# A change to a kernel

A Trainium2 kernel in Tile. Each change is traced through the code before it is run; then its result is given, and at the end why.

## The inputs

From the reference program:

~~~python
D_MODEL = 1024
BATCH = 1
SEQ = 512
DEPTH = 1
CHUNK = 64
Q_BLOCK = 128
MEM_LEN = 256
HEAD_DIM = 64
BR_W = 512
N_BRANCH = 4
A_HEADS = BR_W // (2 * HEAD_DIM)
F_HEADS = BR_W // HEAD_DIM
CONV_W = BR_W
CONV_K = 31
SC_W = BR_W
SC_K = 3
IN_COLS = 3 * BR_W + (3 * BR_W + F_HEADS) + 2 * CONV_W + 3 * SC_W
X_HEADS = 4
X_HEAD_DIM = 128
X_W = X_HEADS * X_HEAD_DIM
D_FF = 2816
FFN_K = 3
EPS = 1e-6
kernel_name = "hybrid_parallel_gated_streaming_encoder"
_drawn_inputs = setup_inputs
def setup_inputs(seed: int = 0) -> dict:
    key = jax.random.key(seed)
    ks = iter(jax.random.split(key, 48))
    L, D = DEPTH, D_MODEL
    def nrm(shape, scale):
        return jax.random.normal(next(ks), shape, jnp.float32) * scale
    def gain(shape):
        return 1.0 + nrm(shape, 0.05)
    return {
        "x": nrm((BATCH, SEQ, D), 1.0),
        "mem": nrm((BATCH, MEM_LEN, D), 1.0),
        "norm_mix_pre": gain((L, D)),
        "norm_mix_post": gain((L, D)),
        "w_in": nrm((L, D, IN_COLS), D ** -0.5),
        "b_fgt": 2.0 + nrm((L, F_HEADS), 0.1),
        "lam_q1": nrm((L, HEAD_DIM), 0.1),
        "lam_k1": nrm((L, HEAD_DIM), 0.1),
        "lam_q2": nrm((L, HEAD_DIM), 0.1),
        "lam_k2": nrm((L, HEAD_DIM), 0.1),
        "diff_norm": gain((L, 2 * HEAD_DIM)),
        "b_glu": nrm((L, 2 * CONV_W), 0.02),
        "conv_dw": nrm((L, CONV_K, CONV_W), CONV_K ** -0.5),
        "conv_dw_b": nrm((L, CONV_W), 0.02),
        "conv_ln_g": gain((L, CONV_W)),
        "conv_ln_b": nrm((L, CONV_W), 0.02),
        "sc_w": nrm((L, SC_K, SC_W), SC_K ** -0.5),
        "w_branch": nrm((L, N_BRANCH, BR_W, D), BR_W ** -0.5),
        "w_gate": nrm((L, D, N_BRANCH * D), D ** -0.5),
        "b_gate": nrm((L, N_BRANCH * D), 0.02),
        "w_out": nrm((L, D, D), D ** -0.5),
        "norm_x_pre": gain((L, D)),
        "norm_x_post": gain((L, D)),
        "norm_mem": gain((L, D)),
        "w_xq": nrm((L, D, X_W), D ** -0.5),
        "w_xkv": nrm((L, D, 2 * X_W), D ** -0.5),
        "w_xo": nrm((L, X_W, D), X_W ** -0.5),
        "norm_ffn_pre": gain((L, D)),
        "norm_ffn_post": gain((L, D)),
        "w_up": nrm((L, D, 2 * D_FF), D ** -0.5),
        "ffn_dw": nrm((L, FFN_K, 2 * D_FF), FFN_K ** -0.5),
        "ffn_dw_b": nrm((L, 2 * D_FF), 0.02),
        "w_down": nrm((L, D_FF, D), D_FF ** -0.5),
    }
def setup_inputs(seed=0):
    import zlib
    import numpy as np
    out = dict(_drawn_inputs(seed))
    spreads = {}
    factors = {'b_fgt': 40.664,
     'lam_q1': 200.0,
     'lam_k2': 200.0,
     'b_glu': 7.569,
     'conv_dw_b': 4.499,
     'conv_ln_g': 2.99,
     'conv_ln_b': 8.0,
     'b_gate': 8.0,
     'ffn_dw_b': 4.171,
     'diff_norm': 3.879,
     'lam_k1': 8.0}
    for name, (base, spread) in spreads.items():
        noise = np.random.default_rng([zlib.crc32(name.encode()), seed]).standard_normal(out[name].shape)
        drawn = base * np.exp(spread * noise) if base else spread * noise
        out[name] = __import__('jax').numpy.asarray(drawn.astype(out[name].dtype))
    for name, factor in factors.items():
        out[name] = (out[name] * factor).astype(out[name].dtype)
    return out
~~~

## The kernel

This version passes the check below. Parts that the changes do not touch are left out, as marked.

~~~python
import math
from collections import deque
from contextlib import ExitStack
from types import SimpleNamespace
import concourse.bass as bass
import concourse.tile as tile
from concourse import mybir
from concourse._compat import with_exitstack
F32 = mybir.dt.float32
F32R = mybir.dt.float32r
AF = mybir.ActivationFunctionType
ALU = mybir.AluOpType
# ... lines 13 to 18 left out
NT = S // P
NK = D // P
BR = 512
HD = 64
# ... lines 23 to 32 left out
O_AQ, O_AK, O_AV, O_FQ, O_FK, O_FV, O_FG = 0, 512, 1024, 1536, 2048, 2560, 3072
# ... lines 34 to 38 left out
    def add(self, gen, name):
        self.queue.append([name, gen, 0.0])
# ... lines 41 to 66 left out
def hybrid_layer(ctx: ExitStack, tc: tile.TileContext, a: dict, out: bass.AP):
    nc = tc.nc
    V, A, G, PE, SP = nc.vector, nc.scalar, nc.gpsimd, nc.tensor, nc.sync
    gp = ctx.enter_context(tc.tile_pool(name="g", bufs=1))
    psum = ctx.enter_context(tc.tile_pool(name="ps", bufs=4, space=PSUM))
    dram = ctx.enter_context(tc.tile_pool(name="dr", bufs=1, space=DRAM))
    turn_of = SimpleNamespace(n=0, shared=True, lows=deque(maxlen=3))
    def bank(tag=None):
        if tag is None:
            turn_of.n += 1
            tag = "av" if turn_of.shared and turn_of.n % 2 else "mm"
        return psum.tile([P, 512], F32, tag=tag, name=f"ps_{tag}", bufs=2)
    def share(shared):
        return None, None, lambda: vars(turn_of).update(n=1, shared=shared)
# ... lines 81 to 93 left out
    ht_tiles = [gp.tile([P, NK, S], F32R, tag=n, name=n) for n in ("hth", "htl")]
# ... lines 95 to 115 left out
    def split(ps, hi, lo, scale=None):
        if scale is None:
            A.copy(hi, ps)
            V.tensor_tensor(lo, ps, hi.bitcast(F32), ALU.subtract)
        else:
            A.activation(hi, ps, AF.Copy if isinstance(scale, float) else AF.Identity, scale=scale)
            V.scalar_tensor_tensor(lo, ps, scale, hi.bitcast(F32), ALU.mult, ALU.subtract)
    def same(ins):
        return ins
    def load_raw(src, shape, order=same, more=False):
# ... lines 126 to 133 left out
            raw = gp.tile([P, WB], F32, tag="wr", name="wr", bufs=2)
        t = raw[:, :n]
        order(SP.dma_start(t.rearrange("p (k c) -> p k c", k=shape[1]) if len(shape) == 3 else t, src))
        return raw, shape
    def split_apart(raw):
        hi, lo = weights_tile("wh"), weights_tile("wl")
        for a, b in ((0, P), (P, NK * P)):
            c = HALF_SHIFT if a else 0
            A.copy(hi[:, a + c:b + c], raw[:, a:b])
            V.tensor_tensor(lo[:, a + HALF_SHIFT:b + HALF_SHIFT], raw[:, a:b], hi[:, a + c:b + c].bitcast(F32),
                            ALU.subtract)
        return FirstApart(hi), lo[:, HALF_SHIFT:HALF_SHIFT + NK * P].rearrange("p (k c) -> p k c", k=NK)
    def split_weights(raw, shape, low=V, order=same, shift=0):
# ... lines 147 to 156 left out
        turn_of.lows.append(low.tensor_tensor(lo, raw[:, :n], hi.bitcast(F32), ALU.subtract).ins)
        return view(hi), view(lo)
    def load_weights(src, shape, low=V, order=same, shift=0, more=False):
        return split_weights(*load_raw(src, shape, more=more), low, order, shift)
# ... lines 161 to 185 left out
    def matmul(ps, lhs, rhs, start, stop, more=False):
        PE.matmul(ps, lhs, rhs, start=start, stop=stop, skip_group_check=more)
        bg.clock += max(int(math.prod(rhs.shape[1:])), 256) * 0.00042
    def transpose(ps, x, n=P):
# ... lines 190 to 195 left out
    def channel_major(ps, w, act, sl=slice(0, S)):
# ... lines 197 to 202 left out
    def by_pass(ps, w, act, sl):
        hi, lo = w
        nk = hi.shape[1]
        for h in range(2):
            ks = range(h * nk // 2, (h + 1) * nk // 2)
            for i, (w_p, x_p) in enumerate(((hi, act[0]), (lo, act[0]), (hi, act[1]))):
                for k in ks:
                    matmul(ps[:, sl], w_p[:, k, :], x_p[:, k, sl], i == k == 0, i == 2 and k == nk - 1)
    def rstd_of(pool, parts, n=1, late=False):
# ... lines 212 to 214 left out
        for i, part in enumerate(parts[1:], 2):
# ... lines 216 to 218 left out
    def normed(pool, x_t, gain, y_t, ends=None):
# ... lines 220 to 223 left out
        for i, g in enumerate(gain):
# ... lines 225 to 241 left out
        return (gp.tile([P, NK, S], F32R, tag="hth", name="hth"),
                gp.tile([P, NK, S], F32R, tag="htl", name="htl"))
    ht = new_ht()
    tc.swap_default_side()
    m1 = tc.tile_pool(name="m1", bufs=1)
# ... lines 247 to 297 left out
    for i, plan in enumerate(plans):
        r_t = m1p.tile([P, P], F32, tag="fbias" if i == 2 else "ck", name=f"rows{i}", bufs=2)
        n = 0
        for name, src, cnt in plan:
            tc.keep_in_program_order(SP.dma_start(r_t[n:n + cnt, :], src))
# ... lines 303 to 327 left out
    wa = [m1p.tile([P, 6 * S], F32R, tag="qk", name="wa", bufs=2)[:, HALF_SHIFT:HALF_SHIFT + 4 * S].rearrange(
        "p (a b) -> p a b", a=4) for _ in range(2)]
# ... lines 330 to 333 left out
    def low_a(i, h):
        keep(G.tensor_tensor(wa[i][:, 2 + h], raw_a[i][:, h], wa[i][:, h].bitcast(F32), ALU.subtract))
# ... lines 336 to 340 left out
        ps = turned[t, half] = bank("av" if half else "tr")
# ... lines 342 to 346 left out
        keep(A.copy(place(t, half, 0), turned[t, half].rearrange("p (k c) -> p k c", k=4)))
    def low(t, half):
        keep(V.tensor_tensor(place(t, half, 1), turned[t, half].rearrange("p (k c) -> p k c", k=4),
                             place(t, half, 0).bitcast(F32), ALU.subtract))
    def first_half(i, p, w, banks):
        for k in range(4):
            for c in range(2):
                keep(PE.matmul(banks[c][:, :S // 2], w[p == 1][:, k, c * P:(c + 1) * P],
                               ht[p == 2][:, i * 4 + k, :S // 2],
                               start=(i, p, k) == (0, 0, 0), stop=(i, p, k) == (1, 2, 3)))
    gained(0, 0)
    turn(0, 0)
    high_a(0, 0)
    low_a(0, 0)
    high(0, 0)
    busy(128)
    gained(1, 0)
    turn(1, 0)
    high(1, 0)
    high_a(0, 1)
    low_a(0, 1)
    gained(0, 1)
    gained(1, 1)
    turn(0, 1)
    first_half(0, 0, w_a[0], glu)
    low(0, 0)
    low(1, 0)
    high(0, 1)
    high_a(1, 0)
    low_a(1, 0)
    turn(1, 1)
    high_a(1, 1)
    low_a(1, 1)
    high(1, 1)
    low(0, 1)
    low(1, 1)
    first_half(0, 1, w_a[0], glu)
    first_half(0, 2, w_a[0], glu)
    for p in range(3):
        first_half(1, p, w_a[1], glu)
    casts = []
    w_g = [split_weights(*raw, V, lambda ins: casts.append(keep(ins)), HALF_SHIFT) for raw in raw_g]
    glu.extend(bank("av") for _ in range(2))
    for i in range(2):
        for p in range(3):
            first_half(i, p, w_g[i], glu[2:])
            if p == 2 - 2 * i:
                with tc.issue_after(casts[-1].ins):
                    y_t = normed(m1p, xs[:, 2 + i], gain, m1p.tile([P, D], F32, tag="ptl", name="nt", bufs=2))
                to_channels(y_t, ht, 2 + i)
    def pc(name, j=0, n=1):
        i, base = where[name]
        return par[i][:, base + j:base + j + n]
    def to_columns():
        ps = bank("tr")
        for i, (r_t, n) in enumerate(rows):
            transpose(ps[:, i * P:i * P + n], r_t[:n, :], n)
        for i, (_, n) in enumerate(rows):
            t = gp.tile([P, P], F32, name=f"par{i}")
            A.copy(t[:, :n], ps[:, i * P:i * P + n])
            par.append(t)
    def scaled(name, n, factor):
        t = small[f"s_{name}"]
        V.tensor_scalar(t, pc(name, 0, n), factor, None, ALU.mult)
        return t
    half = {}
    def finish_init():
        to_columns()
        half["glu"] = scaled("b_glu", 8, 0.5)
        half["gate"] = scaled("b_gate", 32, 0.5)
        half["ln_g"] = scaled("ln_g", 4, 0.5)
        half["ln_b"] = scaled("ln_b", 4, 0.5)
        half["dn"] = scaled("dn", 1, 1.0 - LAMBDA_INIT)
    lam, bfg = small["lam"], small["bfg"]
    class Sums:
        def __init__(self, w, pairs, tile, queue, name):
            self.w, self.tile, self.queue, self.held = w, tile, queue, {}
            self.pairs, self.dram = pairs, dram.tile([pairs * P, 2 * D], F32, name=name)
        def load(self, q):
            if q < self.pairs:
# ... lines 427 to 438 stand in the diff
        def parts(self, phase, job, q):
            rows = [slice((2 * q + i) * P, (2 * q + i + 1) * P) for i in range(2)]
            t2, t1, n4, t3 = (self.dram[q * P:(q + 1) * P, i * S:(i + 1) * S] for i in range(4))
            return {(0, 0): (self.w[rows[0], :S], t2), (0, 1): (t1, t3), (1, 0): (self.w[rows[1], :],),
                    (1, 1): (n4,)}[phase, job]
    def load_parts(raw, parts):
        c = 0
        for x in parts:
            SP.dma_start(raw[:, c:c + x.shape[1]], x)
            c += x.shape[1]
    def activation_sums(x, z, eng):
        eng.tensor_tensor(x[:, 2], x[:, 1], z[:, 1], ALU.add)
        eng.tensor_tensor(x[:, 3], x[:, 0], x[:, 1], ALU.subtract)
        eng.tensor_tensor(x[:, 1], x[:, 2], x[:, 0], ALU.subtract)
        eng.tensor_tensor(z[:, 2], z[:, 0], x[:, 1], ALU.subtract)
    SEVEN = {(0, 0): (("M1", 0), ("M6", 1)), (0, 1): (("M5", 2), ("M7", 3)),
             (1, 0): (("M2", 0), ("M3", 2)), (1, 1): (("M4", 1),)}
    def seven_banks(phase):
        names = (("M2", "sc"), ("M3", "tr"), ("M4", "mm")) if phase else (("M1", "sc"), ("M6", "tr"), ("M5", "mm"),
                                                                         ("M7", "av"))
        return {name: [bank(tag) for _ in range(2)] for name, tag in names}
    def y8(dtype=F32R):
        return m2p.tile([P, 4, S], dtype, tag="y8", name="y8", bufs=2)
    def y8b(dtype=F32R):
        return m2bp.tile([P, 4, S], dtype, tag="y8b", name="y8b", bufs=2)
    acc = [m2p.tile([P, S], F32, tag=f"acc{m}", name=f"acc{m}") for m in range(NK)]
    y = {}
    def taps(dst, src, w, n):
        for k in range(n - 1):
            s = n - 1 - k
            ins = V.scalar_tensor_tensor(dst[:, s:], src[:, :S - s], w(k), dst[:, s:], ALU.mult, ALU.add)
        return ins
    conv_u, conv_y = y8(F32), y8(F32)
    def c_jobs():
        st = {}
        def done(j, part, ps):
            if part == 0:
                st[j] = e4()
                A.activation(st[j][:, 0], ps, AF.Identity, bias=half["glu"][:, j:j + 1], scale=0.5)
                return
            e = st.pop(j)
            A.activation(e[:, 1], ps, AF.Tanh, bias=half["glu"][:, 4 + j:5 + j], scale=0.5)
            V.scalar_tensor_tensor(conv_u[:, j], e[:, 1], 1.0, e[:, 0], ALU.add, ALU.mult)
            bg.add(conv_task(j), "conv")
        def body_second(hi, lo):
            finish_init()
            for j in range(2):
                for part in range(2):
                    ps = glu[part * 2 + j]
                    for i in range(2):
                        w = (w_g if part else w_a)[i]
                        for k in range(4):
                            sl, kk = slice(S // 2, S), i * 4 + k
                            c = slice(j * P, (j + 1) * P)
                            mm3(ps[:, sl], w[0][:, k, c], w[1][:, k, c], ht[0][:, kk, sl], ht[1][:, kk, sl],
                                kk == 0, kk == NK - 1)
                    done(j, part, ps)
        yield w_g[0], None, body_second
        for j in range(2, 4):
            for part in range(2):
                def body(hi, lo, j=j, part=part):
                    ps = bank()
                    channel_major(ps, (hi, lo), ht)
                    done(j, part, ps)
                yield *cols(w_in, (O_CG if part else O_CA) + j * P), body, V, keep if j == 2 else same
    def lam_task():
        keep(G.dma_start(bfg, a["b_fgt"][0].partition_broadcast(P)))
        e = e4()
        vec = e[:, 0, :6 * HD].rearrange("p (i c) -> p i c", i=6)
        for i in range(2):
            G.dma_start(vec[:, i, :], a[f"lam_q{i + 1}"][0].partition_broadcast(P))
            G.dma_start(vec[:, 2 + i, :], a[f"lam_k{i + 1}"][0].partition_broadcast(P))
        V.tensor_tensor(vec[:, 4:6], vec[:, 0:2], vec[:, 2:4], ALU.mult)
        prods = e[:, 1, 0:2]
        V.tensor_reduce(prods, vec[:, 4:6], AX.X, ALU.add)
        A.activation(prods, prods, AF.Exp)
        V.tensor_tensor(lam, prods[:, 0:1], prods[:, 1:2], ALU.subtract)
        V.tensor_scalar(lam, lam, LAMBDA_INIT, None, ALU.add)
        yield 0.5, 0.0
    conv_ends = []
    qk_ends = {}
    def conv_task(j):
        n = 31
        dst, src = conv_y[:, j], conv_u[:, j]
        with tc.issue_after(conv_ends[j - 2]) if j > 1 else ExitStack():
            V.tensor_scalar(dst, src, pc("conv_dw", 30 * 4 + j), pc("conv_b", j), ALU.mult, ALU.add)
        yield 0.5, 0.0
        for k in range(n - 1):
            s = n - 1 - k
            ins = V.scalar_tensor_tensor(dst[:, s:], src[:, :S - s], pc("conv_dw", k * 4 + j), dst[:, s:],
# ... lines 529 to 532 left out
    def squares(dst, src, n):
        V.transpose(dst.rearrange("p (b n c) -> p n b c", b=4, c=32), src.rearrange("p (n b c) -> p n b c", b=4, c=32))
    def turn(dst, src, n, between, name, blocks_first=False):
        t = dram.tile([P, n * P], F32, name=name)
        if blocks_first:
            V.transpose(between, src)
        else:
            squares(between, src, n)
# ... lines 541 to 544 left out
        for b in range(4):
            G.dma_start(dst[b * 32:b * 32 + 32].rearrange("r (i x) -> r i x", i=4), form[b])
        yield 0.0, 5.0
    def conv_norm_task():
        xn = m1p.tile([P, 6, S], F32, tag="qk", name="xn", bufs=2)
# ... lines 550 to 565 left out
        for t in range(NT):
# ... lines 567 to 571 left out
            V.tensor_scalar(tokens[:, t], tokens[:, t], mv[:, 0:1], r, ALU.subtract, ALU.mult)
# ... lines 573 to 588 left out
        for j in range(4):
            after = ((O_AQ, 0), (O_AK, 0), (O_AQ, 1), (O_AK, 1))[j]
            while after not in qk_ends:
# ... lines 592 to 594 left out
            with tc.issue_after(qk_ends[after][0]):
# ... lines 596 to 625 left out
    def v_jobs(c0, dst):
        st = {}
        for kb in range(4):
            def body(hi, lo, kb=kb):
                if kb == 0:
                    st["ps"] = [bank() for _ in range(NT)]
                if kb == 3:
                    v = m1p.tile([P, 2, NT, BR], F32R, tag="v", name="v")
                    dst.append((v[:, 0], v[:, 1]))
                for t in range(NT):
# ... lines 636 to 640 left out
                    if kb == 3:
                        split(st["ps"][t], dst[0][0][:, t], dst[0][1][:, t])
            yield *cols(w_in, c0, BR, kb * 2, 2), body
    def qk_jobs(cq, ck, j, then, tag=None):
        st = {}
        rows = (slice(0, HD), slice(HD, P))
        def body_q(hi, lo):
            qk = st["qk"] = m1p.tile([P, 6, S], F32R, tag="qk", name="qk", bufs=2)
            for c, r in enumerate(rows):
# ... lines 650 to 652 left out
            for c, r in enumerate(rows):
                copy = A.copy(qk[r, c], ps[r])
                low = V.tensor_tensor(qk[rows[1 - c], c], ps[r], qk[r, c].bitcast(F32), ALU.subtract)
            qk_ends[cq, j] = copy.ins, low.ins
        def body_k(hi, lo):
# ... lines 658 to 660 left out
            for c, r in enumerate(rows):
                A.copy(qk[r, 2 + c], ps[r])
                copy = A.copy(qk[rows[1 - c], 2 + c], ps[r])
                low = V.tensor_tensor(qk[r, 4 + c], ps[r], qk[r, 2 + c].bitcast(F32), ALU.subtract)
            qk_ends[ck, j] = copy.ins, low.ins
            then(qk)
# ... lines 667 to 673 left out
        ps = bank("tr")
# ... lines 675 to 678 left out
    def values(ps, terms, pt, half):
        n = 2 * half + 2
        for kt in range(n):
            q0 = P if kt == n - 1 else 0
            passes = terms(kt)
            for i, (v, p) in enumerate(passes):
# ... lines 685 to 692 left out
    def a_task(h, qk, v):
        es, pt, av = {}, None, None
        for step in range(6):
# ... lines 696 to 706 left out
            if step < 4:
# ... lines 708 to 724 left out
                V.scalar_tensor_tensor(e[:, 0, :w], e[:, 0, :w], st[:, 6:7], e[:, 1, :w], ALU.mult,
                                       ALU.subtract)
# ... lines 727 to 734 left out
        yield from turn(x, o, NT, sq, f"head_tok{h}")
# ... lines 736 to 745 left out
        yield from turn(o, x, NT, sq, f"head_chan{h}", True)
        heads_at[h] = "turned"
        while h == 3 and (O_FK, 1) not in qk_ends:
# ... lines 749 to 752 left out
        with tc.issue_after(qk_ends[O_FK, 1][0]) if h == 3 else ExitStack():
# ... lines 754 to 760 left out
    def vf_jobs(dst):
        ps, held = {}, []
        groups = ((0, 256), (256, 520))
        def products(kb, tokens):
            hi, lo = held[kb]
            for t in tokens:
                sl = slice(t * P, (t + 1) * P)
                for k in range(2):
                    kk = kb * 2 + k
                    for g, (c0, c1) in enumerate(groups):
                        mm3(ps[t, g][:, :c1 - c0], ht[0][:, kk, sl], ht[1][:, kk, sl], hi[:, k, c0:c1],
                            lo[:, k, c0:c1], kk == 0, kk == NK - 1)
        def done(t):
            for g in range(2):
                hs = slice(4 * g, 4 * g + 4)
                split(ps[t, g][:, :256].rearrange("p (h c) -> p h c", h=4), dst[0][:, t, hs, 0], dst[0][:, t, hs, 1])
            V.tensor_copy(dst[1][:, t], ps[t, 1][:, 256:264])
        for kb in range(4):
            def body(hi, lo, kb=kb):
# ... lines 780 to 787 left out
                dst.append(m1p.tile([P, NT, 8, 2, HD], F32R, tag="v", name="v"))
                dst.append(small["fz_raw"].rearrange("p (t h) -> p t h", t=NT))
# ... lines 790 to 799 left out
                forget_gates(dst[1])
            yield *cols(w_in, O_FV, BR + 8, kb * 2, 2), body
    def forget_gates(z_raw):
# ... lines 803 to 811 left out
        V.tensor_tensor(z, z, d, ALU.subtract)
        V.tensor_scalar(d, u, -1.0, None, ALU.add)
        V.tensor_tensor(d, e, d, ALU.subtract)
        V.reciprocal(u, u)
        V.tensor_tensor(d, d, u, ALU.mult)
        V.tensor_tensor(z, z, d, ALU.subtract)
# ... lines 818 to 831 left out
    def f_task(p, qk, v):
# ... lines 833 to 841 left out
        while p == 0 and ((O_FK, 1) not in qk_ends or heads_at[3] != "done"):
            yield 0.0, 0.5
        es, pts, av = {}, None, None
        for step in range(6):
# ... lines 846 to 862 left out
            if step < 4:
# ... lines 864 to 866 left out
                for j in range(2):
# ... lines 868 to 872 left out
                                    compare_op=ALU.is_ge, fill=BIG, base=0, channel_multiplier=1)
                    ps = bank("sc")
                    scores(ps, qk, j, qt * P, w)
                    with tc.issue_after(qk_ends[O_FK, 1][1]) if p + step == 0 else ExitStack():
                        V.tensor_tensor_reduce(e[:, j, :w], ps[:, :w], bias[:, :w], scale=1.0,
                                               scalar=-3.0e38, op0=ALU.add, op1=ALU.max,
                                               accum_out=st[:, j:j + 1])
                V.tensor_scalar(st[:, 2:4], st[:, 0:2], -HD ** -0.5, None, ALU.mult)
                for j in range(2):
                    A.activation(e[:, j, :w], e[:, j, :w], AF.Exp, bias=st[:, 2 + j:3 + j],
                                 scale=HD ** -0.5, accum_out=st[:, 4 + j:5 + j])
                V.reciprocal(st[:, 6:8], st[:, 4:6])
                for j in range(2):
                    V.tensor_scalar(e[:, j, :w], e[:, j, :w], st[:, 6 + j:7 + j], None, ALU.mult)
                cost += 0.6 + 0.0038 * w
            yield cost, 4.5
        if "f" not in y:
            y["f"] = (y8(), y8())
        e = e4()
        for j in range(2):
            A.copy(e[0:HD, j], av[j][HD:P])
            V.tensor_tensor(e[j * HD:(j + 1) * HD, 0], av[j][0:HD], e[0:HD, j], ALU.add)
        split(e[:, 0], y["f"][0][:, p], y["f"][1][:, p])
        yield 1.8, 0.0
    first_branch = 3
    def gate_blocks(n, key, dst=lambda m: acc[m], last=None, apart=False):
        waiting = dram.tile([NK * P, S], F32, name="gates") if apart else None
        branches = []
        def gate_tile():
            return m2p.tile([P, S], F32, tag="ge", name="ge", bufs=2)
        for m0 in range(0, NK, 2):
            st = {}
            def body_g(hi, lo, m, st=st):
                ps = bank()
                channel_major(ps, (hi, lo), ht)
                e = gate_tile()
                A.activation(e, ps, AF.Tanh, bias=half["gate"][:, n * 8 + m:n * 8 + m + 1], scale=0.5)
                if apart:
                    A.dma_start(waiting[m * P:(m + 1) * P, :], e)
                else:
                    st[m] = e
            def body_b(hi, lo, m0=m0, st=st):
                if apart:
                    for m in (m0, m0 + 1):
                        st[m] = gate_tile()
                        SP.dma_start(st[m], waiting[m * P:(m + 1) * P, :])
                for i in range(2):
                    m = m0 + i
                    ps = bank()
                    channel_major(ps, (hi[:, :, i * P:(i + 1) * P], lo[:, :, i * P:(i + 1) * P]), y[key])
                    e = st[m]
                    if n == first_branch:
                        V.scalar_tensor_tensor(acc[m], e, 1.0, ps, ALU.add, ALU.mult)
                    else:
                        V.scalar_tensor_tensor(e, e, 1.0, ps, ALU.add, ALU.mult)
                        V.tensor_tensor(dst(m), acc[m], e, ALU.add)
                    if last is not None:
                        last(m)
            for i in range(2):
                yield *cols(w_gate, n * D + (m0 + i) * P), lambda hi, lo, m=m0 + i, f=body_g: f(hi, lo, m)
            branch = *cols(w_branch[n], m0 * P, 2 * P, 0, 4), body_b
            if apart:
                branches.append(branch)
            else:
                yield branch
        yield from branches
    va, vf = [], []
    ns = SimpleNamespace()
    def then(f):
        return None, None, f
    def kv_blocks(p):
        return qk_jobs(O_FQ, O_FK, p, lambda qk: bg.add(f_task(p, qk, vf), "f"), None if p else "av")
    def mixer_jobs():
        yield from c_jobs()
        yield then(lambda: bg.add(lam_task(), "lam"))
        yield from d_jobs()
        yield then(lambda: bg.add(conv_norm_task(), "conv"))
        wide = m1p.tile([P, NT, D], F32, tag="v", name="wide")
        free = iter([wide[:, i] for i in (0, 1, 2, 3) * 4])
        ns.out_sums = out_sums = Sums(w_out, NK // 2, lambda: next(free), SP, "out_sums")
# ... lines 953 to 961 stand in the diff
                yield then(lambda f=steps[i]: f[0](f[1]))
# ... lines 963 to 992 stand in the diff
        yield from kv_blocks(0)
        ga = gate_blocks(0, "a")
        for p in range(1, 4):
            yield from kv_blocks(p)
            yield then(lambda: bg.drain("a3"))
            for _ in range(4):
                yield next(ga)
        yield then(lambda: bg.drain("f"))
    def new_pool(name, right):
        if right:
            tc.swap_default_side()
        pool = tc.tile_pool(name=name, bufs=1, reuse_waits="tile")
        handle = pool.__enter__()
        if right:
            tc.swap_default_side()
        return pool, handle
    def close(pool):
        pool.__exit__(None, None, None)
    def stage(tag, name):
        return ns.xm.tile([P, D], F32, tag=tag, name=name)
    def open_last_branch():
        close(m1)
        close(m2b)
        ns.xm_, ns.xm = new_pool("xm", True)
        ns.mt = (ns.xm.tile([P, NK, MEM], F32R, tag="mth", name="mth"),
                 ns.xm.tile([P, NK, MEM], F32R, tag="mtl", name="mtl"))
        ns.kx = (ns.xm.tile([P, 4, MEM], F32R, name="kxh"), ns.xm.tile([P, 4, MEM], F32R, name="kxl"))
        ns.gain = stage("s0", "g_mem")
        G.dma_start(ns.gain, a["norm_mem"][0].partition_broadcast(P))
        bg.add(mem_task(), "mem")
        ns.mix_, ns.mixp = new_pool("mix", True)
        ns.mix, ns.mix_parts, ns.wide = {}, {}, None
        qa = [mix_tile("qa0", 4)]
        hl = [[mix_tile(f"m{i}{q}", 4) for i in range(2)] for q in range(NK // 2)]
        qa.append(mix_tile("qa1", 4))
        ns.mix_a, ns.mix_b, ns.spare = qa, mix_tile("qb", 12), hl
    def mix_tile(tag, n, dtype=F32):
        return ns.mixp.tile([P, n, S // 2], dtype, tag=tag, name="mix")
    def mix_place(m):
        if m % 2 == 0:
            q = m // 2
            ns.mix[q] = (ns.mix_a.pop(0) if ns.mix_a else mix_tile(f"qa{q % 2}", 4)), ns.mix_b[:, 3 * q:3 * q + 3]
        return ns.mix[m // 2][m % 2][:, 0:2].rearrange("p a b -> p (a b)")
    def mix_done(m):
        if m % 2:
            activation_sums(*ns.mix[m // 2], V)
            mix_split(0, m // 2)
    def mix_split(phase, q):
        x = ns.mix[q][phase]
        n = x.shape[1]
        hi, lo = (t[:, :n] for t in (mix_tile(f"m{i}{q}", 4, F32R) for i in range(2)))
        split(x, hi, lo, 0.5)
        ns.mix_parts[phase, q] = hi, lo
    def mem_task():
        for t in range(2):
            m_t = stage("s1", "m_t")
            G.dma_start(m_t, mem_d[t * P:(t + 1) * P, :])
            y_t = normed(ns.xm, m_t, [ns.gain], stage("s2", "mn"))
            if t == 0:
                space(ns.xm, "gap8", 96)
            yield 1.3, 3.0
            yield from turn(y_t, y_t, NK, m_t, f"mem_chan{t}")
            by_chan = y_t.rearrange("p (b k c) -> p k b c", b=4, k=NK)
            for i in range(2):
                ks = slice(i * 4, i * 4 + 4)
                split(by_chan[:, ks], *(x[:, ks, t * P:(t + 1) * P].rearrange("p k (b c) -> p k b c", b=4) for x in ns.mt))
                yield 0.7, 1.0
    def kx_jobs():
        for h in range(4):
            def body(hi, lo, h=h):
                ps = bank()
                channel_major(ps, (hi, lo), ns.mt, slice(0, MEM))
                split(ps[:, :MEM], ns.kx[0][:, h], ns.kx[1][:, h])
            yield *cols(w_xkv, h * P), body, V, same, HALF_SHIFT, True
    def vx_jobs():
        st = {}
        for kb in range(4):
            def body(hi, lo, kb=kb):
                if kb == 0:
                    st["ps"] = [bank() for _ in range(2)]
                for t in range(2):
                    sl = slice(t * P, (t + 1) * P)
                    for k in range(2):
                        kk = kb * 2 + k
                        mm3(st["ps"][t], ns.mt[0][:, kk, sl], ns.mt[1][:, kk, sl], hi[:, k], lo[:, k],
                            kk == 0, kk == NK - 1)
                    if kb == 3:
                        if t == 0:
                            ns.vx = (ns.work.tile([P, 2, BR], F32R, tag="mix_u", name="vxh"),
                                     ns.xm.tile([P, 2, BR], F32R, tag="s2", name="vxl"))
                        split(st["ps"][t], ns.vx[0][:, t], ns.vx[1][:, t])
            yield *cols(w_xkv, BR, BR, kb * 2, 2), body, V, same, 0, True
    def last_branch_jobs():
        yield then(open_last_branch)
        gf = gate_blocks(1, "f", mix_place, mix_done)
        down = ns.sums
        def places(q):
            down.tile = iter([t.rearrange("p a b -> p (a b)") for t in ns.spare[q]]).__next__
        def load(q, place):
            places(place)
            down.load(q)
# ... lines 1094 to 1103 stand in the diff
            if i == 1:
                yield share(True)
            for f in steps.get(i, ()):
                yield then(f)
    def half_norm(ps, gain, dst, i):
        sl = slice(i * 512, (i + 1) * 512)
        ms = ns.work.tile([P, 1], F32, tag=f"pm{i}", name=f"pm{i}", bufs=4)
        junk = ns.work.tile([P, 512], F32, tag="junk", name="junk", bufs=2)
        A.activation(junk, ps, AF.Square, scale=1.0 / math.sqrt(D), accum_out=ms)
        V.tensor_tensor(dst[:, sl], ps, gain[:, sl], ALU.mult)
        return ms
    def norm_task(t, ms, scaled, src, gain, act):
        if act is ns.hx and t > 1:
            with tc.issue_after(ns.normed[1]):
                V.tensor_tensor(scaled, scaled, ns.post, ALU.mult)
        V.scalar_tensor_tensor(ns.out[t], scaled, rstd_of(ns.work, ms), src, ALU.mult, ALU.add)
        if act is ns.hx:
            load_x(t + 2)
        else:
            SP.dma_start(ns.kept[t * P:(t + 1) * P, :], ns.out[t])
        y_t = normed(ns.work, ns.out[t], [gain], ns.work.tile([P, D], F32, tag="nt", name="nt", bufs=2), ns.normed)
        yield 2.5, 7.0
        plain = None
        if act is not ns.hx:
            if ns.plain is None:
                ns.plain = [ns.xp.tile([P, 4, S], F32, tag=tag, name="plain") for tag in ("xqh", "xql")]
            plain = ns.plain
        to_channels(y_t, act, t, plain)
        yield 1.2, 0.0
    def load_x(t):
        if t < NT:
            ns.x[t] = ns.work.tile([P, D], F32, tag="xin", name="xin", bufs=2)
            G.dma_start(ns.x[t], x_d[t * P:(t + 1) * P, :])
    def open_mix_out():
        close(m2)
        ns.res_, resp = new_pool("res", False)
        ns.xr, ns.normed = None, []
        ns.res = resp
        ns.out = [resp.tile([P, D], F32, name=f"res{t}") for t in range(NT)]
        ns.work_, ns.work = new_pool("work", False)
        ns.mix_u = ns.work.tile([P, 2, S], F32, tag="mix_u", name="mix_u")
        ns.wide = gp.tile([P, NK // 2, D], F32, tag="hth", name="wide")
        ns.post, ns.pre = stage("s0", "g_post"), stage("s1", "g_pre")
        G.dma_start(ns.post, a["norm_mix_post"][0].partition_broadcast(P))
        G.dma_start(ns.pre, a["norm_x_pre"][0].partition_broadcast(P))
        ns.x = {}
        load_x(0)
        load_x(1)
    def mix_out_jobs():
        pairs = NK // 2
        jobs = [(0, q, job) for q in range(pairs) for job in range(2)]
        for q in range(0, pairs, 2):
            jobs += [(1, q, 0), (1, q + 1, 0), (1, q, 1)]
        raws, banks, held, ms = [], {}, [], {}
        cuts = [slice(i * S, (i + 1) * S) for i in range(2)]
        def load(n):
            while len(raws) < min(n, len(jobs)):
                phase, q, job = jobs[len(raws)]
                if ns.wide is None:
                    raw = gp.tile([P, WB], F32, tag="wr", name="wr", bufs=2)[:, :D]
                else:
                    raw = ns.wide[:, len(raws) % 4]
                parts = ns.out_sums.parts(phase, job, q)
                load_parts(raw, parts + ns.out_sums.parts(phase, job, q + 1) if len(parts) == 1 and job else parts)
                raws.append(raw)
        def weights(n):
            phase, q, job = jobs[n]
            load(n + 1 if ns.wide is None else n + 3)
            hi, lo = weights_tile("wh")[:, :D], weights_tile("wl")[:, :D]
            split(raws[n], hi, lo)
            return [(hi[:, c], lo[:, c]) for c in cuts],
        def products(n, ws, name=None, tokens=range(2)):
            phase, q, job = jobs[n]
            todo = [(m, a, q, w) for (m, a), w in zip(SEVEN[phase, job], ws)]
            if (phase, job) == (1, 1):
                todo = [(m, a, q + i, w) for m, a, *_ in todo for i, w in enumerate(ws)]
            for m, a, q, w in todo:
                if name in (None, m):
                    hi, lo = ns.mix_parts[phase, q]
                    for t in tokens:
# ... lines 1184 to 1247 left out
        ps = bank("sc")
# ... lines 1249 to 1266 left out
        ps = bank("tr")
# ... lines 1268 to 1277 left out
        held = []
# ... lines 1279 to 1320 left out
        held = []
# ... lines 1322 to 1357 left out
    def token_terms():
        b11, b12, b21, b22 = (ns.plain[k][:, :, i * S // 2:(i + 1) * S // 2] for k in range(2) for i in range(2))
        ns.terms = t1, t2, t3, t4 = [term_tile(i) for i in range(4)]
        V.tensor_tensor(t1, b12, b11, ALU.subtract)
        V.tensor_tensor(t2, b22, t1, ALU.subtract)
        V.tensor_tensor(t3, b22, b12, ALU.subtract)
        V.tensor_tensor(t4, b21, t2, ALU.subtract)
    def split_terms():
        for i, places in enumerate(((4, 5), (6, 7), (0, 1), (2, None))):
# ... lines 1367 to 1369 left out
    def quart_sums(n, behind):
        if ns.quart_sums is None:
            ns.quart_terms, ns.quart_sums = [], []
        for q in range(len(ns.quart_sums), min(n, NF // 2)):
# ... lines 1374 to 1380 left out
            with tc.issue_after(behind):
                V.tensor_tensor(two[:, 0], x[:, 1], x[:, 3], ALU.add)
                V.tensor_tensor(two[:, 1], x[:, 0], x[:, 1], ALU.subtract)
            V.tensor_tensor(x[:, 1], two[:, 0], x[:, 0], ALU.subtract)
# ... lines 1385 to 1387 left out
    def up_jobs():
        st, held = {}, []
        groups = GROUPS_AT
        raws = {}
        def first_and_taps(c, j, i, src):
            ch = i * NF + j
            st["first"] = A.activation(c[:, i], src, AF.Identity, bias=pc("fb", ch), scale=pc("fdw2", ch)).ins
            st["taps"] = taps(c[:, i], src, lambda k: pc("fdw01", k * 44 + ch), 3).ins
# ... lines 1396 to 1406 left out
        def late_sums():
            spare = [ns.quart[q].rearrange("p a b -> p (a b)") for q in (8, 9)] * 4
            ns.sums.tile, ns.sums.queue = lambda: spare.pop(0), G
            for q in range(7, NF // 2):
                ns.sums.load(q)
                yield
                with tc.issue_after(st["taps"]):
                    ns.sums.add(q)
                ns.sums.store(q)
# ... lines 1416 to 1433 left out
        def load_pairs(j):
            for m in (j + 1, j + 2):
                raws[m] = [ring(name="wg"), ring(name="wv")]
                for i, raw in enumerate(raws[m]):
# ... lines 1438 to 1440 left out
        class Seven:
            def __init__(self, j):
                self.j, self.w = j, {}
            def weights(self, name, raw):
                hi, lo = split_weights(raw, [P, NK, P], V, same, HALF_SHIFT)
                for i, m in enumerate(name):
                    self.w[m] = hi[:, 4 * i:4 * i + 4], lo[:, 4 * i:4 * i + 4]
            def first_weights(self):
# ... lines 1449 to 1451 left out
                with tc.issue_after(st["taps"]):
                    V.tensor_tensor(su[:, :S], v[:, :S], v[:, S:], ALU.add)
                V.tensor_tensor(su[:, S:], su[:, :S], g[:, :S], ALU.subtract)
                V.tensor_tensor(v[:, :S], g[:, :S], v[:, :S], ALU.subtract)
                V.tensor_tensor(g[:, S:], g[:, S:], su[:, S:], ALU.subtract)
# ... lines 1457 to 1468 left out
            def product(self, ps, name, b, first=True):
                hi, lo = self.w[name]
                for k in range(4):
                    for i, (w_p, x_p) in enumerate(((hi, b[0]), (hi, b[1]), (lo, b[0]))):
# ... lines 1473 to 1476 left out
            def add(self, i, t, ps):
                V.tensor_tensor(self.u[:, i, t], self.u[:, i, t], ps[:, :S // 2], ALU.add)
# ... lines 1479 to 1593 left out
        while j < NF:
            yield from (group_jobs if j in groups else plain_jobs)(j)
            j += 3 if j in groups else 1
    def down_jobs():
        pairs, hold, half = NF // 2, 4, S
        order = [(phase, q) for phase in range(2) for q in range(pairs)]
        raws, parts, held, banks = [], {}, [], {}
        def load(n):
            while len(raws) < min(n, 2 * len(order)):
                (phase, q), job = order[len(raws) // 2], len(raws) % 2
                raw = ring()
                load_parts(raw, ns.sums.parts(phase, job, q))
                raws.append(raw)
        def split_to(hi, lo, x):
            A.copy(hi, x)
            parts["low"] = V.tensor_tensor(lo, x, hi.bitcast(F32), ALU.subtract).ins
# ... lines 1610 to 1616 left out
        def activations(phase, q):
            if (phase, q) == (0, 0):
                hi, lo = (gp.tile([P, WB], F32R, tag="wr", name="wr", bufs=2) for _ in range(2))
# ... lines 1620 to 1630 left out
            if phase:
                new = ns.fp.tile([P, S + 64], F32, tag="s4l", name="one", bufs=2)[:, :S // 2]
                V.tensor_tensor(new, x[:, 2], x[:, 1], ALU.subtract)
# ... lines 1634 to 1640 left out
        def weights(phase, q, job):
            n = 2 * (phase * pairs + q) + job
            load(n + 3)
# ... lines 1644 to 1679 left out
                m1 = gp.tile([P, WB], F32, tag="wr", name="wr", bufs=2)
# ... lines 1681 to 1685 left out
                    V.tensor_tensor(u[:, t], parts["m1"][:, t], banks["M6"][t], ALU.add)
# ... lines 1687 to 1698 left out
        def result(t, i, x, dst, pieces=1):
            ms[t, i] = square(x, pieces)
            V.tensor_tensor(dst, x, ns.post[:, gains[i]], ALU.mult)
# ... lines 1702 to 1733 left out
            spare.append(gp.tile([P, WB], F32, tag="wr", name="wr", bufs=2)[:, :D])
# ... lines 1735 to 1774 left out
    def all_jobs():
        yield from mixer_jobs()
        yield from last_branch_jobs()
        yield then(lambda: bg.drain("mem"))
        yield then(open_mix_out)
        yield from mix_out_jobs()
        yield from kx_jobs()
        yield from vx_jobs()
        yield then(open_cross)
        yield from xq_jobs()
        yield then(open_cross_out)
        yield from cross_out_jobs()
        yield from up_jobs()
        yield from down_jobs()
# ... lines 1789 to 1795 left out
def kernel(**inputs):
# ... lines 1797 to 1799 left out
    from concourse import mybir as _mybir
    from concourse.bass_utils import run_bass_kernel_spmd as _run
# ... lines 1802 to 1812 left out
~~~

## The check

Each version is built for the chip and then run in the instruction-level simulator with its race detector on. The run must end, and the outputs must be finite and agree with the reference within bounds. A version can fail by a data race, a semaphore race, a deadlock, NaN or inf, wrong values, a read of memory that it has not written, or a refusal by the build. The simulator fills memory that was never written with NaN and refuses most reads of bytes that still belong to an earlier tile. Tile gives a tile its slot at its first write; tiles of one tag take their slots in the order in which the code first writes them, while other ready work may be reordered; a deadlock over slots is found when the kernel is built.

## Change 1, to the kernel above

~~~diff
--- before.py
+++ after.py
@@ -427,12 +427,12 @@
                 self.held[q] = [self.tile() for _ in range(2)]
                 for i, x in enumerate(self.held[q]):
                     self.queue.dma_start(x, self.w[(2 * q + i) * P:(2 * q + i + 1) * P, :])
-        def add(self, q, steps=range(4)):
+        def add(self, q):
             (b11, b12), (b21, b22) = ((x[:, :S], x[:, S:]) for x in self.held[q])
-            for i in steps:
-                dst, src, op = ((b22, b12, ALU.subtract), (b12, b11, ALU.subtract), (b11, b22, ALU.add),
-                                (b21, b11, ALU.subtract))[i]
-                V.tensor_tensor(dst, dst, src, op)
+            V.tensor_tensor(b22, b22, b12, ALU.subtract)
+            V.tensor_tensor(b12, b12, b11, ALU.subtract)
+            V.tensor_tensor(b11, b22, b11, ALU.add)
+            V.tensor_tensor(b21, b21, b11, ALU.subtract)
         def store(self, q):
             for i, x in enumerate(self.held.pop(q)):
                 self.queue.dma_start(self.dram[q * P:(q + 1) * P, i * D:(i + 1) * D], x)
@@ -953,9 +953,9 @@
         steps = {5: (out_sums.load, 0), 6: (out_sums.load, 1), 9: (out_sums.add, 0), 10: (out_sums.store, 0),
                  11: (out_sums.add, 1)}
         ns.sums = down = Sums(w_down, NF // 2, lambda: next(free), SP, "sums")
-        def sums_of(q, steps=range(4)):
-            with tc.issue_after(turn_of.lows[0]) if q < 2 else ExitStack():
-                down.add(q, steps)
+        def sums_of(q):
+            with tc.issue_after(turn_of.lows[0]):
+                down.add(q)
         for i, job in enumerate(gate_blocks(3, "d")):
             yield job
             if i in steps:
@@ -963,30 +963,23 @@
         yield then(lambda: y.pop("d"))
         vj = v_jobs(O_AV, va)
         yield then(lambda: (out_sums.store(1), out_sums.load(2), out_sums.load(3)) and None)
-        for f, q in ((out_sums.add, 2), (out_sums.add, 3)):
+        yield then(lambda: (out_sums.add(2), out_sums.store(2), down.load(0)) and None)
+        yield then(lambda: (out_sums.add(3), out_sums.store(3), down.load(1)) and None)
+        for q in range(2):
             yield next(vj)
-            yield then(lambda f=f, q=q: f(q))
-            yield then(lambda q=q: out_sums.store(q))
-        for q in range(2):
-            yield then(lambda q=q: down.load(q))
-        for i, job in enumerate(vj):
-            yield job
-            yield then(lambda q=i: sums_of(q))
-        yield then(lambda: down.store(0))
+            yield then(lambda q=q: sums_of(q))
+            yield then(lambda q=q: down.store(q))
+        yield from vj
         gc = gate_blocks(2, "c", apart=True)
         for h, n in enumerate((0, 2, 4, 6)):
             yield from qk_jobs(O_AQ, O_AK, h, lambda qk, h=h: bg.add(a_task(h, qk, va), "a3" if h == 3 else "a"))
             if n == 0:
                 yield share(False)
-                yield then(lambda: (down.store(1), down.load(2)) and None)
             for i in range(n):
                 if (n, i) == (6, 2):
                     yield then(lambda: bg.drain("conv"))
                 yield next(gc)
-                if n == 6 and i > 1:
-                    yield then(lambda i=i: sums_of(2, (i - 2,)))
         yield then(lambda: bg.drain("a"))
-        yield then(lambda: down.store(2))
         yield then(lambda: bg.drain("a3", lambda: heads_at.get(3) in (3, "values")))
         yield from vf_jobs(vf)
         yield then(lambda: bg.drain("a3", lambda: heads_at[3] == "turned"))
@@ -1094,10 +1087,10 @@
         def add(q):
             with tc.issue_after(turn_of.lows[0]):
                 down.add(q)
-        steps = {0: (lambda: load(3, 3),), 1: (lambda: load(4, 2),), 2: (lambda: add(3),),
-                 3: (lambda: down.store(3), lambda: add(4)), 4: (lambda: down.store(4), lambda: load(5, 3)),
-                 5: (lambda: load(6, 2),), 6: (lambda: add(6),), 7: (lambda: down.store(6), lambda: add(5)),
-                 8: (lambda: down.store(5),)}
+        steps = {0: (lambda: load(2, 3), lambda: load(3, 1)), 1: (lambda: load(4, 2),), 2: (lambda: add(2),),
+                 3: (lambda: down.store(2), lambda: add(3)), 4: (lambda: down.store(3), lambda: load(5, 3), lambda: add(4)),
+                 5: (lambda: down.store(4), lambda: load(6, 2)), 6: (lambda: add(5),),
+                 7: (lambda: down.store(5), lambda: add(6), lambda: down.store(6))}
         down.queue = G
         for i, job in enumerate(gf):
             yield job
~~~

### Trace

1. The diff, hunk by hunk.
- `Sums.add` loses `steps`. Four `V.tensor_tensor` calls are written out on the SBUF quarters b11, b12, b21 and b22.
- `sums_of` loses `steps`, and `tc.issue_after(turn_of.lows[0])` is now unconditional.
- In `mixer_jobs`, adds, stores and loads on `wide` (pool `m1`, tag "v") move before and between the `v_jobs` bodies. The load, add and store of down pair 2 vanish there.
- In `last_branch_jobs`, `steps` now handles pairs 2 to 6. The spare tiles `m{i}1` (place 1) are used for the first time.
- No PSUM tag, hand-written semaphore or tile shape changes.

2. `add`: is the arithmetic the same?
- The old table ran b22 = b22 − b12, b12 = b12 − b11, b11 = b11 + b22, b21 = b21 − b11.
- The new lines keep that order. The third is `V.tensor_tensor(b11, b22, b11, ALU.add)`, with its operands swapped under a commutative add.
- `parts` still names the columns t2, t1, n4, t3: the store with i=0 holds b11|b12 and the one with i=1 holds b21|b22.
- In the old code b11 and b12 also sat at columns 0 and S of the first tile, so the mapping is unchanged. Values are equal.
- Each operand is a full 128-partition fp32 SBUF slice. Both inputs start at partition 0, so the Trainium skill's warning about two SBUF inputs starting in different quadrants does not apply.

3. Is there a caller left that passes `steps`?
- `out_sums.add` is called with one index from the dict `steps = {5: ..., 9: (out_sums.add, 0), ...}` through `f[0](f[1])`.
- `sums_of(q)` and the `add(q)` of the last branch pass one argument, and `late_sums` calls `ns.sums.add(q)`.
- No printed caller passes two.

4. The `free` iterator has sixteen entries, 0,1,2,3 four times. By hand:
- out_sums.load(0) takes 0,1; load(1) takes 2,3; load(2) takes 0,1; load(3) takes 2,3.
- down.load(0) takes 0,1; down.load(1) takes 2,3.
- Twelve entries are used, so `next` never runs dry.

5. Does each reuse in `wide` come after the earlier content is stored?
- out_sums.store(0) runs at gate step 10, and out_sums.store(1) opens the first `then`, before load(2) and load(3) in the same tuple.
- `(out_sums.add(2), out_sums.store(2), down.load(0)) and None` evaluates left to right. The store reads slices 0 and 1 before the load overwrites them.
- `out_sums.add(3), out_sums.store(3), down.load(1)` does the same on 2 and 3.
- The Trainium skill says that a DMA does not become ordered by sharing a queue, and that the completion semaphore is what orders dependent DMAs. These accesses go through tracked tile slices, so Tile emits the waits for write-after-read and read-after-write.

6. Tag "v" has one slot, since pool `m1` has `bufs=1`. Could `wide` block `v`?
- `v` is created in the body with `kb == 3`.
- The new sequence is body 0, sums_of(0), store(0), body 1, sums_of(1), store(1), then `yield from vj` with bodies 2 and 3.
- The last access to `wide` is therefore store(1), written before the first write of `v`. The old code still touched `wide` after that write; the new order removes that shape.
- `Sums.store` pops `held`, and nothing printed reads `wide` later.

7. Does the unconditional `issue_after(turn_of.lows[0])` close a cycle?
- At sums_of(0) the deque holds weight lows already traced, because `split_weights` appends the instruction when it is made. The edge points backwards in the code.
- Could that low wait for something after sums_of(0)? It needs its raw data and a weight slot, freed by earlier matmuls. Those need PSUM banks, freed by the preceding gate bodies.
- If the driver splits ahead, the low may belong to a later job, but its slot is freed by products and not by `v`'s splits. For kb 0 to 2, no product waits on `wide`.
- The prefetch depth of the driver stands in left-out lines. At sums_of(1), two v bodies earlier than before, the chosen low can only be an earlier one than the old code's.

8. Is every down pair still covered exactly once?
- `NF` is 2816/128 = 22, so there are 11 pairs. The mixer does 0 and 1, the last branch 2, 3, 4, 5 and 6, and `late_sums` does `range(7, NF // 2)`, that is 7 to 10.
- No DRAM row of `sums` is left unwritten before `down_jobs` reads it.

9. Last branch, walked by step. `gate_blocks(1, "f", ...)` gives twelve jobs; the branch bodies are 2, 5, 8 and 11, for q = 0, 1, 2 and 3. `mix_done` on odd m calls `mix_split(0, q)`, which creates new tiles `m{i}{q}`.
- i=0: load(2, place 3), load(3, place 1). i=1: load(4, place 2). i=2: add(2).
- i=3: store(2), add(3). i=4: store(3), load(5, place 3), add(4).
- i=5: store(4), load(6, place 2). i=6: add(5). i=7: store(5), add(6), store(6).
- Every add follows its load, and every store follows its add and pops `held`. Places 3 and 2 are stored before reloading.

10. Do the spare tiles give up their slots in time?
- Place 1 (`m01`, `m11`) ends with store(3) at i=4; body 5 writes the new `m01` afterwards.
- Place 2 ends with store(6) at i=7, before body 8. Place 3 ends with store(5) at i=7, before body 11.
- Place 0 is untouched. No old accessor follows a new tile of its tag, so no slot cycle forms there.
- The closest margin is store(6), one step ahead of body 8. add(6) waits behind `lows[0]`, a weight low whose slot is freed by products rather than by `mix_split`'s output.

11. Sizes: `mix_tile(f"m{i}{q}", 4)` is 4 × 256 = 1024 fp32, which rearranges to [P, 1024]. That matches the w_down row slice of D = 1024. Two tiles per place satisfy the two calls of `self.tile()`, and `places` makes a fresh iterator per load. Since `load(2, 3)` and `load(3, 1)` are separate calls, the second iterator does not disturb the first.

12. Is place 1 written before it is read? `down.load(3)` fills both whole tiles before `add(3)` reads them. Their bytes may come from the closed `m1` and `m2b`. All of that code is traced before `open_last_branch`: "f" is drained, and `gc` is exhausted by 0+2+4+6 = 12 jobs. The "mix" pool has `reuse_waits="tile"`.

13. Removed waits: the block with `sums_of(2, (i - 2,))`, `down.store(2)` and `down.store(1), down.load(2)` disappears whole. store(1) reappears in the q loop and pair 2 reappears on queue G. `yield share(False)` stays. No wait is orphaned.

14. Weighing: no fault was found. The riskiest new access is load(3) into place 1, closed by `store(3)` at i=4 before body 5; next is add(6)/store(6) just before body 8. The remaining doubt is a schedule-level slot deadlock through unseen driver lines. The forecast is a pass.

Verdict before the run: it passes the check (chance of passing: 90 in 100).

### Result

The version passed the check. It also gave the right result on a Trainium2 chip.

## Why change 1 passed

A near version deadlocked:

~~~text
DeadlockException: Deadlock detected!
Tile wide_5496 (needed by I-5507, InstDMACopy from kernel.py::447) is waiting for a slot of tag 'hth' of pool 'g' (bufs=1); all of that tag's slots are held by hth_74.
Tile qk_2229 (needed by I-2230, InstMemset from kernel.py::650) is waiting for a slot of tag 'qk' (without tag= or offset=, a tile's tag is its name) of pool 'm1' (bufs=2); all of that tag's slots are held by qk_1841, qk_1950.
Tile v_1796 (needed by I-1803, InstTensorCopy from kernel.py::118) is waiting for a slot of tag 'v' (without tag= or offset=, a tile's tag is its name) of pool 'm1' (bufs=1); all of that tag's slots are held by wide_1034.
[cut]
~~~

From that version to this one (the hunks that bear on the fault; 2 others are left out):

~~~diff
--- before.py
+++ after.py
@@ -954,7 +954,7 @@
                  11: (out_sums.add, 1)}
         ns.sums = down = Sums(w_down, NF // 2, lambda: next(free), SP, "sums")
-        def sums_of(q, steps=range(4), behind=None):
-            with tc.issue_after(behind or turn_of.lows[0]):
-                down.add(q, steps)
+        def sums_of(q):
+            with tc.issue_after(turn_of.lows[0]):
+                down.add(q)
         for i, job in enumerate(gate_blocks(3, "d")):
             yield job
@@ -964,14 +964,11 @@
         vj = v_jobs(O_AV, va)
         yield then(lambda: (out_sums.store(1), out_sums.load(2), out_sums.load(3)) and None)
-        for f, q in ((out_sums.add, 2), (out_sums.add, 3)):
+        yield then(lambda: (out_sums.add(2), out_sums.store(2), down.load(0)) and None)
+        yield then(lambda: (out_sums.add(3), out_sums.store(3), down.load(1)) and None)
+        for q in range(2):
             yield next(vj)
-            yield then(lambda f=f, q=q: f(q))
-            yield then(lambda q=q: out_sums.store(q))
-        for q in range(2):
-            yield then(lambda q=q: down.load(q))
-        for i, job in enumerate(vj):
-            yield job
-            yield then(lambda q=i: sums_of(q))
-        yield then(lambda: down.store(0))
+            yield then(lambda q=q: sums_of(q))
+            yield then(lambda q=q: down.store(q))
+        yield from vj
         gc = gate_blocks(2, "c", apart=True)
         for h, n in enumerate((0, 2, 4, 6)):
@@ -979,13 +976,9 @@
             if n == 0:
                 yield share(False)
-                yield then(lambda: (down.store(1), down.load(2)) and None)
             for i in range(n):
                 if (n, i) == (6, 2):
                     yield then(lambda: bg.drain("conv"))
                 yield next(gc)
-                if n == 6 and i > 1:
-                    yield then(lambda i=i: sums_of(2, (i - 2,), qk_ends[(O_AQ, O_AK)[i % 2], i // 2 + 1][1]))
         yield then(lambda: bg.drain("a"))
-        yield then(lambda: down.store(2))
         yield then(lambda: bg.drain("a3", lambda: heads_at.get(3) in (3, "values")))
         yield from vf_jobs(vf)
~~~

The easiest place to break is tag "v" of pool `m1`, which has one slot. `wide` must be released before `v` is first written at `kb == 3`. The change puts every access to `wide` ahead of that: `sums_of(q)` and `down.store(q)` for q = 0 and 1 follow bodies 0 and 1, and only then comes `yield from vj`. The adds wait behind `turn_of.lows[0]`, a weight split already traced.

The near version kept pair 2 in `wide` long after that point. Its adds were `sums_of(2, (i - 2,), qk_ends[(O_AQ, O_AK)[i % 2], i // 2 + 1][1])`, so they waited for the low parts of heads 2 and 3. The message shows the ring: v_1796 waits for wide_1034, and qk_2229 (likely head 2's tile) waits for qk_1841 and qk_1950 (likely heads 0 and 1). Those can be freed only after their q and k projections, which need the PSUM banks that `v_jobs` holds until its splits write `v`. The wait of wide_5496 on 'hth' is likely only a consequence.

The kernel before the change also used `wide` that late. `if q < 2 else ExitStack()` protected it: pair 2's adds carried no edge and could be scheduled before `v`. The rule comes from the message and the code: a slot's release must not depend on work that cannot run until the tile waiting for that slot is written.

The trace in hindsight. The forecast was right. Step 6 decided it: `down.store(1)` comes after body 1, before `kb == 3` writes `v`. Step 7 supplied the other half, that the `lows[0]` edge points back to a traced weight split. The recount agrees: twelve of sixteen `free` entries, 22 // 2 = 11 pairs with 2 to 6 in the last branch, twelve gate jobs with bodies at 2, 5, 8 and 11, and 1024 columns per spare tile.

Step 7 rested on the driver's left-out split-ahead depth. The passing result settles that doubt and step 14's slot-deadlock doubt for this version. Step 6 noted that the old code touched `wide` after `v` without naming what made that safe, the missing edge on pair 2.

To carry over. When a change moves work on a tile whose one-slot tag a later tile needs, or adds `tc.issue_after` to that work, check that each such instruction, with the instruction it is put behind, can finish without anything that needs the later tile.
